# A change to a kernel

A Trainium2 kernel in raw Bass. Each change is traced through the code before it is run; then its result is given, and at the end why.

## The inputs

From the reference program:

~~~python
D_MODEL = 1024
BATCH = 1
SEQ = 1024
DEPTH = 1
DEC_BATCH = 1
DEC_SEQ = 32
PAST_LEN = 2048
CHUNK = 64
HEAD_DIM = 64
N_SB_HEADS = 8
N_SWA_HEADS = 8
N_SWA_KV_HEADS = 2
SWA_GROUP = N_SWA_HEADS // N_SWA_KV_HEADS
WINDOW = 128
N_BAND = WINDOW // CHUNK + 1
SB_BLOCK = 128
SB_WIDTH = N_SB_HEADS * HEAD_DIM
SWA_WIDTH = N_SWA_HEADS * HEAD_DIM
SWA_KV_WIDTH = N_SWA_KV_HEADS * HEAD_DIM
MIX_WIDTH = SB_WIDTH + SWA_WIDTH
IN_WIDTH = 3 * SB_WIDTH + SWA_WIDTH + 2 * SWA_KV_WIDTH
SPLITS = (SB_WIDTH, 2 * SB_WIDTH, 3 * SB_WIDTH, 3 * SB_WIDTH + SWA_WIDTH,
          3 * SB_WIDTH + SWA_WIDTH + SWA_KV_WIDTH)
N_KEYS = 128
N_EXPERTS = N_KEYS * N_KEYS
N_PEER_HEADS = 8
PEER_QUERY_DIM = 256
PEER_HALF = PEER_QUERY_DIM // 2
PEER_TOPK = 16
PEER_BLOCK = 128
RMS_EPS = 1e-6
kernel_name = 'stickbreak_swa_peer_streaming_step'
_drawn_inputs = setup_inputs
def setup_inputs(seed: int = 0) -> dict:
    key = jax.random.key(seed)
    ks = jax.random.split(key, 20)
    def nrm(k, shape, scale):
        return jax.random.normal(k, shape, jnp.float32) * scale
    return {
        'x_prompt': nrm(ks[0], (BATCH, SEQ, D_MODEL), 1.0),
        'x_sample': nrm(ks[1], (DEC_BATCH, DEC_SEQ, D_MODEL), 1.0),
        'cache_sb_k': nrm(ks[2], (DEPTH, DEC_BATCH, PAST_LEN, N_SB_HEADS, HEAD_DIM), 1.0),
        'cache_sb_v': nrm(ks[3], (DEPTH, DEC_BATCH, PAST_LEN, N_SB_HEADS, HEAD_DIM), 1.0),
        'cache_swa_k': nrm(ks[4], (DEPTH, DEC_BATCH, WINDOW, N_SWA_KV_HEADS, HEAD_DIM), 1.0),
        'cache_swa_v': nrm(ks[5], (DEPTH, DEC_BATCH, WINDOW, N_SWA_KV_HEADS, HEAD_DIM), 1.0),
        'norm_mix': 1.0 + nrm(ks[6], (DEPTH, D_MODEL), 0.1),
        'w_in': nrm(ks[7], (DEPTH, D_MODEL, IN_WIDTH), D_MODEL ** -0.5),
        'swa_sinks': nrm(ks[8], (DEPTH, N_SWA_HEADS), 1.0),
        'norm_sb_out': 1.0 + nrm(ks[9], (DEPTH, SB_WIDTH), 0.1),
        'norm_swa_out': 1.0 + nrm(ks[10], (DEPTH, SWA_WIDTH), 0.1),
        'w_out': nrm(ks[11], (DEPTH, MIX_WIDTH, D_MODEL), MIX_WIDTH ** -0.5),
        'norm_ffn': 1.0 + nrm(ks[12], (DEPTH, D_MODEL), 0.1),
        'w_peer_q': nrm(ks[13], (DEPTH, D_MODEL, N_PEER_HEADS * PEER_QUERY_DIM), D_MODEL ** -0.5),
        'peer_keys_1': nrm(ks[14], (DEPTH, N_KEYS, PEER_HALF), PEER_HALF ** -0.5),
        'peer_keys_2': nrm(ks[15], (DEPTH, N_KEYS, PEER_HALF), PEER_HALF ** -0.5),
        'peer_u': nrm(ks[16], (DEPTH, N_EXPERTS, D_MODEL), D_MODEL ** -0.5),
        'peer_v': nrm(ks[17], (DEPTH, N_EXPERTS, D_MODEL), 0.5),
        'norm_final': 1.0 + nrm(ks[18], (D_MODEL,), 0.1),
    }
def setup_inputs(seed=0):
    import zlib
    import numpy as np
    out = dict(_drawn_inputs(seed))
    spreads = {}
    factors = {}
    for name, (base, spread) in spreads.items():
        noise = np.random.default_rng([zlib.crc32(name.encode()), seed]).standard_normal(out[name].shape)
        drawn = base * np.exp(spread * noise) if base else spread * noise
        out[name] = __import__('jax').numpy.asarray(drawn.astype(out[name].dtype))
    for name, factor in factors.items():
        out[name] = (out[name] * factor).astype(out[name].dtype)
    return out
~~~

## The kernel

This version passes the check below. Parts that the changes do not touch are left out, as marked.

~~~python
from contextlib import ExitStack
import numpy as np
import concourse.bass as bass
from concourse import mybir
ALU = mybir.AluOpType
ACT = mybir.ActivationFunctionType
AXX = mybir.AxisListType.X
F32 = mybir.dt.float32
U32 = mybir.dt.uint32
P = 128
DM = 1024
DK = DM // P
SEQ = 1024
NT = SEQ // P
TS = 32
TOK = SEQ + TS
# ... lines 17 to 26 left out
PH = 8
TOPK = 16
# ... lines 29 to 31 left out
SCALE = HD ** -0.5
MASKED = -1e30
LOWEST = -3.0e38
PAIR_ROWS = [(a, TOPK // (a + 1)) for a in range(TOPK)]
# ... lines 36 to 41 stand in the diff
    before = (s[:, None] < s[None, :]).astype(np.float32)
    c = {
        "ident": np.eye(P, dtype=np.float32),
        "neg_suffix": -suffix,
        "neg_ones": -np.ones((P, P), np.float32),
        "visible": before,
        "hidden": np.tile((1 - before) * np.float32(MASKED), (1, 4)).astype(np.float32),
        "rank_iota": np.tile(np.arange(NCAND, dtype=np.float32), (P, 1)),
    }
    slopes = (2.0 ** (-8.0 * np.arange(1, NH + 1, dtype=np.float32) / NH)).astype(np.float32)
    q, k = np.arange(P), np.arange(2 * P) - P
    dist = np.abs(q[:, None] - k[None, :]).astype(np.float32)
    lo = (q // CHUNK) * CHUNK - WIN
    seen = (k[None, :] >= lo[:, None]) & (k[None, :] < lo[:, None] + WIN + CHUNK)
    bias = np.where(seen[:, None, :], -slopes[None, :, None] * dist[:, None, :], MASKED)
    first = np.where((k >= 0)[None, None, :], bias, MASKED)
# ... lines 58 to 63 stand in the diff
    nc.scalar.activation(work, mean, ACT.Ln)
    act.drain()
    return nc.scalar.activation(out, work, ACT.Exp, scale=-0.5)
def rsqrt_newton(nc, dve, mean, guess, work, out):
    nc.vector.tensor_tensor(work, guess, guess, ALU.mult)
    dve.drain()
    nc.vector.tensor_tensor(work, work, mean, ALU.mult)
    dve.drain()
    nc.vector.tensor_scalar(work, work, -0.5, 1.5, ALU.mult, ALU.add)
    dve.drain()
    return nc.vector.tensor_tensor(out, work, guess, ALU.mult)
def hold(engine, sem, value):
    engine.wait_ge(sem, value)
    engine.nop(nofuse=True)
# ... lines 78 to 81 left out
def projection_phase(nc, io):
    with ExitStack() as ctx:
        sb = lambda name, shape: ctx.enter_context(nc.sbuf_tensor(name, shape, F32))
        ps = lambda name, shape: ctx.enter_context(nc.psum_tensor(name, shape, F32))
        sem = lambda name: ctx.enter_context(nc.semaphore(name))
        ident = sb("p1_ident", [P, P])
        g_mix = sb("g_mix", [P, DK])
        x_in = sb("x_in", [P, 2, DM])
        squares = sb("squares", [P, 2, DM])
        stat = sb("p1_stat", [P, 2, 6])
        xnT = sb("xnT", [P, DK, TOK])
# ... lines 93 to 132 left out
        def _(sp):
            sp.dma_start(ident[:], io["ident"]).then_inc(s_const, 16)
            sp.dma_start(g_mix[:], io["norm_mix"].rearrange("o (k p) -> p (o k)", p=P),
                         allow_slow_non_contiguous=True).then_inc(s_const, 16)
            def load_x(t, s, pair, rows):
                sp.wait_ge(s_xnT, t + 1)
                src = io["x_prompt"][bass.ds(t * P, P), :] if rows == P else io["x_sample"]
                sp.dma_start(x_in[0:rows, s, :], src).then_inc(s_x[s], 16)
            tiles(sp, load_x)
            def load_w(c, s):
                src = io["w_in"].rearrange("(k p) n -> p k n", p=P)[:, :, bass.ds(c * P, P)]
                sp.dma_start(w[:, s, :, :], src).then_inc(s_w[s], 16)
            load_w(0, 0)
            load_w(1, 1)
            with sp.Fori(0, C_END // 2 - 1) as pair:
                for s in range(2):
                    sp.wait_ge(s_mm, pair * 2 + (s + 1))
                    load_w(pair * 2 + (s + 2), s)
        @block.scalar
        def _(act):
            act.preload_act_table_set("natural_log_exp_and_others")
            def square(t, s, pair, rows):
                act.wait_ge(s_x[s], (pair + 1) * 16)
# ... lines 156 to 161 left out
            act.sem_inc(s_evA, 2)
            def evacuate(c, s, pair, kv, lo):
                act.wait_ge(s_mm, c + 1)
                act.wait_ge(s_st[s], pair * 16)
                act.wait_ge(s_tr, {C_QSB: 2, C_QSW: 10, C_KVSW: 10}[lo] if kv is None or lo == C_KVSW else kv + 1)
                scale = SCALE if kv is None else 1.0
                nc.scalar.activation(stage[:, s, 0:512], acc[s][:, 0:512], ACT.Copy, scale=scale)
                nc.scalar.activation(stage[:, s, SEQ:TOK], acc[s][:, 1024:1024 + TS], ACT.Copy,
                                     scale=scale).then_inc(s_evA, 1)
            columns(act, [evacuate])
        @block.vector
        def _(dve):
            dve.sem_inc(s_xnT, 2)
            dve.wait_ge(s_const, 32)
            def normalise(t, s, pair, rows):
                dve.wait_ge(s_sq, t + 1)
                nc.vector.tensor_scalar(stat[0:rows, s, 1:2], stat[0:rows, s, 0:1], 1.0 / DM, EPS,
                                        ALU.mult, ALU.add).then_inc(s_mean, 1)
# ... lines 180 to 187 left out
                src = acc[s][:, 0:DM].rearrange("p (k t) -> p k t", k=DK)[:, :, 0:rows]
# ... lines 189 to 192 left out
            def evacuate(c, s, pair, kv, lo):
# ... lines 194 to 196 left out
                nc.vector.tensor_scalar(stage[:, s, 512:1024], acc[s][:, 512:1024],
                                        SCALE if kv is None else 1.0, None, ALU.mult).then_inc(s_evD, 1)
            def natural(c, s, pair, kv, lo):
# ... lines 200 to 202 left out
                dve.wait_ge(s_ns[s], (pair - lo // 2) * 32 if lo == C_KV else (C_QSW - C_KV) // 2 * 32)
                nc.vector.tensor_copy(nat[:, s, 0:NT, :], turn[:].rearrange("p (t n) -> p t n", t=NT))
                nc.vector.tensor_copy(nat[0:TS, s, NT, :], acc[s][0:TS, 1152:1280]).then_inc(s_nat, 1)
            columns(dve, [evacuate, natural])
        @block.tensor
        def _(pe):
# ... lines 209 to 217 left out
            pe.sem_inc(s_tr, 2)
            pe.wait_ge(s_xnT, 2 + NT + 1)
            def project(c, s, pair, kv, lo):
                pe.wait_ge(s_w[s], (pair + 1) * 16)
# ... lines 222 to 233 left out
            def turn_natural(c, s, pair, kv, lo):
# ... lines 235 to 241 left out
                nc.tensor.transpose(acc[s][0:TS, 1152:1280], stage[:, s, SEQ:TOK], ident[:]).then_inc(s_tr, 1)
            columns(pe, [project, turn_natural])
        @block.gpsimd
        def _(pool):
# ... lines 246 to 249 left out
            def store_natural(c, s, pair, kv, lo):
# ... lines 251 to 254 left out
                pool.dma_start(io["nat"][0:SEQ, col].rearrange("(t p) n -> p t n", p=P),
                               nat[:, s, 0:NT, :]).then_inc(s_ns[s], 16)
                pool.dma_start(io["nat"][SEQ:TOK, col], nat[0:TS, s, NT, :]).then_inc(s_ns[s], 16)
# ... lines 258 to 261 left out
def attention_phase(nc, io):
    with ExitStack() as ctx:
        sb = lambda name, shape: ctx.enter_context(nc.sbuf_tensor("at_" + name, shape, F32))
        ps = lambda name, shape: ctx.enter_context(nc.psum_tensor("at_" + name, shape, F32))
        sem = lambda name: ctx.enter_context(nc.semaphore(name))
        ident = sb("ident", [P, P])
# ... lines 268 to 296 left out
        xnT = sb("xnT_sb", [P, DK, P])
# ... lines 298 to 309 left out
        z = ps("z", [P, 4 * 512])
        o_sb = ps("o_sb", [P, 512])
        wide = ps("wide", [P, 1024])
        o_sw = ps("o_sw", [P, 512])
# ... lines 314 to 320 stand in the diff
            step(0, True)
            with engine.Fori(1, NT) as t:
                step(t, False)
        def key_blocks(engine, t, first, n, diagonal, earlier):
            def one(step, j):
                step(engine.snap(n), t, j)
                engine.reg_add(n, n, 1)
            one(diagonal, t)
            if not first:
                with engine.Fori(0, t) as back:
# ... lines 331 to 336 left out
        def _(sync):
# ... lines 338 to 344 left out
            for dst, src in loads:
                sync.dma_start(dst, src).then_inc(S["const"], 16)
            for k0, g in ((0, "norm_sb_out"), (4, "norm_swa_out")):
                sync.dma_start(g_out[:, k0:k0 + 4], io[g].rearrange("o (k p) -> p (o k)", p=P),
                               allow_slow_non_contiguous=True).then_inc(S["const"], 16)
            sync.wait_ge(S["zeroed"], 4)
            n = counter(sync)
            def load_k(n, t, j):
                hold(sync, S["z"], n + 1)
                j = tile_index(nc, j)
                src = io["projT"][4:8, :, bass.ds(j * P, P)].rearrange("c p t -> p c t")
                sync.dma_start(kT[:], src).then_inc(S["k"], 16)
            def tile(t, first):
                hold(sync, S["z"], sync.snap(n) + 1)
                for half in range(2):
                    rows = slice(half * HD, (half + 1) * HD)
                    src = io["projT"][0:4, rows, bass.ds(t * P, P)].rearrange("c p t -> p c t")
                    sync.dma_start(q_pad[rows, :, half, :], src).then_inc(S["q"], 16)
                hold(sync, S["q"], (t + 1) * 32)
                key_blocks(sync, t, first, n, load_k, load_k)
            tiles(sync, tile)
            load_k(sync.snap(n), 0, 0)
            def group(g):
                base = (3 - g) * 512
                hold(sync, S["ckT"], g * 2)
                sync.dma_start(cache_k[:], io["cache_sb_k"][bass.ds(base, 512), :].rearrange(
                    "(b s) c -> s b c", s=P)).then_inc(S["ck"], 16)
                hold(sync, S["cpv"], g + 1)
                sync.dma_start(cache_v[:], io["cache_sb_v"][bass.ds(base, 512), :].rearrange(
                    "(b s) c -> s b c", s=P)).then_inc(S["cv"], 16)
# ... lines 375 to 388 left out
            ):
                sync.dma_start(dst, src).then_inc(S["copies"], 16)
            sync.wait_ge(S["copies"], 160)
        @block.gpsimd
        def _(pool):
# ... lines 394 to 397 left out
            def load_v(n, t, j):
                hold(pool, S["pv"], n + 1)
                j = tile_index(nc, j)
                pool.dma_start(v_blk[:], io["nat"][bass.ds(j * P, P), SBW:2 * SBW]).then_inc(S["v"], 16)
            def load_halves(dst, c, t0, n_tok, sem):
                for half in range(2):
                    rows = slice(half * HD, (half + 1) * HD)
                    pool.dma_start(dst[rows, :, half, :], io["projT"][c:c + 4, rows, bass.ds(t0, n_tok)].rearrange(
                        "c p t -> p c t")).then_inc(sem, 16)
            def load_kw(dst, col, t0, n_tok, sem):
                for half in range(2):
                    rows = slice(half * HD, (half + 1) * HD)
                    pool.dma_start(dst[rows, :, col:col + n_tok], io["projT"][C_KVSW, :, bass.ds(t0, n_tok)].rearrange(
                        "(n d) t -> d n t", d=HD)).then_inc(sem, 16)
            def stores(t, rows, tokens):
                hold(pool, S["h"], t + 1)
                pool.dma_start(io["h"][tokens, :], h[0:rows, :]).then_inc(S["h_out"], 16)
# ... lines 415 to 422 stand in the diff
                load_halves(qw_pad, C_QSW, t * P, P, S["sw_in"])
                if first:
                    load_kw(kw, 0, 0, P, S["sw_in"])
                    load_kw(kw, P, 0, P, S["sw_in"])
                else:
                    load_kw(kw, 0, t * P - P, 2 * P, S["sw_in"])
                hold(pool, S["pvw"], t * 2)
                for b in range(2):
                    row = t * P + (b - 1) * P if not (first and b == 0) else 0
                    pool.dma_start(vw[:, b, :], io["nat"][bass.ds(row, P), 1152:1280]).then_inc(S["sw_in"], 16)
                hold(pool, S["h"], t)
                pool.dma_start(x_res[:], io["x_prompt"][bass.ds(t * P, P), :]).then_inc(S["x_in"], 16)
                key_blocks(pool, t, first, n, load_v, load_v)
                if first:
                    hold(pool, S["nm"], 2)
                    pool.dma_start(alibi[:].rearrange("p h k -> p (h k)"), io["alibi"][1]).then_inc(S["bias"], 16)
                stores(t, P, bass.ds(t * P, P))
# ... lines 440 to 451 left out
            pool.dma_start(x_res[0:TS, :], io["x_sample"]).then_inc(S["x_in"], 16)
# ... lines 453 to 457 left out
        def _(act):
            act.preload_act_table_set("natural_log_exp_and_others")
            n = counter(act)
            def softplus_part(src, ready, ready_n, done):
                hold(act, ready, ready_n)
                nc.scalar.activation(soft[0:src.shape[0], 0:src.shape[1]], src, ACT.Abs)
                act.drain()
                view = soft[0:src.shape[0], 0:src.shape[1]]
                nc.scalar.activation(view, view, ACT.Exp, scale=-1.0)
                act.drain()
                nc.scalar.activation(view, view, ACT.Ln, bias=1.0).then_inc(done, 1)
            def pair(n, t, j):
# ... lines 470 to 474 left out
            def window(u, f, rows, keys):
# ... lines 476 to 482 left out
                turned = wide[:].rearrange("p (k t) -> p k t", k=DK)
                if rows == P:
                    nc.scalar.activation(win_pT[:], turned, ACT.Copy).then_inc(S["pTe"], 1)
                else:
                    nc.scalar.activation(win_pT[:, 0:DK:2, 0:rows], turned[:, 0:DK:2, 0:rows], ACT.Copy)
                    nc.scalar.activation(win_pT[0:TS, 1:DK:2, 0:rows], turned[0:TS, 1:DK:2, 0:rows],
                                         ACT.Copy).then_inc(S["pTe"], 1)
            def tail(t, rows):
# ... lines 491 to 497 left out
                nc.scalar.activation(merged[0:rows, 0:512], o_sb[0:rows, :], ACT.Copy,
                                     scale=stat[0:rows, 5, 0:1]).then_inc(S["mA"], 1)
                act.wait_ge(S["h"], t + 1)
                nc.scalar.activation(junk[0:rows, :], h[0:rows, :], ACT.Square,
                                     accum_out=stat[0:rows, 0, 0:1]).then_inc(S["ssh"], 1)
                act.wait_ge(S["meanh"], t + 1)
                rsqrt_guess(nc, act, stat[0:rows, 1, 0:1], stat[0:rows, 2, 0:1],
# ... lines 505 to 514 stand in the diff
                    window(t * 2 + f, f, P, 2 * P)
                tail(t, P)
            tiles(act, tile)
            softplus_part(z[0:TS, 0:256], S["cz"], 1, S["cln"])
            act.wait_ge(S["ctri"], 1)
            nc.scalar.activation(probs[0:TS, 0:256], z[0:TS, 0:256], ACT.Exp).then_inc(S["ca"], 1)
            with act.Fori(1, 5) as g:
                act.wait_ge(S["tk"], g * 2 - 1)
                act.wait_ge(S["cz"], g)
                nc.scalar.activation(cache_kT[:, 0:2, :, :].rearrange("p b m s -> p (b m s)"), z[:, 1024:2048],
                                     ACT.Copy).then_inc(S["ckT"], 1)
                softplus_part(z[:, 0:1024], S["cz"], g + 1, S["cln"])
                act.wait_ge(S["ctri"], g + 1)
                act.wait_ge(S["cpv"], g)
                nc.scalar.activation(probs[:], z[:, 0:1024], ACT.Exp).then_inc(S["ca"], 1)
            act.wait_ge(S["kws_turn"], 1)
            act.wait_ge(S["qs_in"], N_QS * 16)
            nc.scalar.activation(kws[:, :, 0:WIN], wide[:, 0:256].rearrange("p (n s) -> p n s", n=2),
                                 ACT.Copy).then_inc(S["kws_copied"], 1)
# ... lines 534 to 537 left out
        def _(dve):
            dve.wait_ge(S["const"], 12 * 16)
# ... lines 540 to 544 left out
            def diagonal(n, t, j):
# ... lines 546 to 550 left out
                dve.drain()
                view = sp[:].rearrange("p (h q) -> p h q", h=NH)
                nc.vector.tensor_tensor(view, view, visible[:].unsqueeze(1).broadcast_to([P, NH, P]),
                                        ALU.mult).then_inc(S["sp"], 1)
            def earlier(n, t, j):
                dve.wait_ge(S["tri"], n + 1)
                nc.vector.tensor_tensor(later[:], later[:], sp[:], ALU.add)
                dve.drain()
                dve.wait_ge(S["ln"], n + 1)
                nc.vector.scalar_tensor_tensor(sp[:], z[:, bass.ds((n % 2) * 1024, 1024)], 0.0, soft[:],
                                               ALU.max, ALU.add).then_inc(S["sp"], 1)
            def window(u, f, rows, keys, bias):
                dve.wait_ge(S["zs"], u + 1)
                dve.wait_ge(S["tp"], u)
                scores = win_s[0:rows, :, 0:keys]
                nc.vector.tensor_tensor(scores, wide[0:rows, :].rearrange("p (h k) -> p h k", h=4)[:, :, 0:keys],
                                        bias, ALU.add)
                dve.drain()
                nc.vector.tensor_reduce(win[0:rows, 0, :], scores, AXX, ALU.max)
                dve.drain()
                nc.vector.tensor_tensor(win[0:rows, 1, :], win[0:rows, 0, :], sinks[0:rows, 4 * f:4 * f + 4], ALU.max)
                dve.drain()
                nc.vector.tensor_tensor(win[0:rows, 3, :], sinks[0:rows, 4 * f:4 * f + 4], win[0:rows, 1, :],
                                        ALU.subtract)
                nc.vector.tensor_scalar(win[0:rows, 2, :], win[0:rows, 1, :], -1.0, None, ALU.mult).then_inc(S["nm"], 1)
                dve.wait_ge(S["p"], u + 1)
                nc.vector.tensor_tensor(win[0:rows, 4, :], win[0:rows, 4, :], win[0:rows, 5, :], ALU.add)
                dve.drain()
                nc.vector.reciprocal(rden[0:rows, 4 * f:4 * f + 4], win[0:rows, 4, :])
            def tail(t, rows):
                hold(dve, S["pvw"], t * 2 + 2)
                hold(dve, S["pv"] if rows == P else S["cpv"], dve.snap(n) + 1 if rows == P else 5)
                dve.drain()
                nc.vector.tensor_tensor(
                    merged[0:rows, 512:1024].rearrange("p (h d) -> p h d", h=NH),
                    o_sw[0:rows, :].rearrange("p (h d) -> p h d", h=NH),
                    rden[0:rows, :].unsqueeze(2).broadcast_to([rows, NH, HD]), ALU.mult).then_inc(S["msw"], 1)
                dve.wait_ge(S["ssq"], t + 1)
                nc.vector.tensor_scalar(stat[0:rows, 1, :], stat[0:rows, 0, :], 1.0 / 512, EPS,
                                        ALU.mult, ALU.add).then_inc(S["mean2"], 1)
                dve.wait_ge(S["guess2"], t + 1)
                rsqrt_newton(nc, dve, stat[0:rows, 1, :], stat[0:rows, 3, :], stat[0:rows, 4, :], stat[0:rows, 5, :])
                dve.drain()
                nc.vector.tensor_scalar(merged[0:rows, 512:1024], merged[0:rows, 512:1024], stat[0:rows, 5, 1:2],
                                        None, ALU.mult).then_inc(S["mB"], 1)
                dve.wait_ge(S["tm"], t + 1)
                nc.vector.tensor_tensor(mergedT[:, :, 0:rows],
                                        wide[:].rearrange("p (k t) -> p k t", k=DK)[:, :, 0:rows],
                                        g_out[:].unsqueeze(2).broadcast_to([P, DK, rows]), ALU.mult).then_inc(S["mTe"], 1)
                dve.wait_ge(S["op"], t + 1)
                dve.wait_ge(S["x_in"], t * 16 + 16)
                dve.wait_ge(S["h_out"], t * 16)
                nc.vector.tensor_tensor(h[0:rows, :], wide[0:rows, :], x_res[0:rows, :], ALU.add).then_inc(S["h"], 1)
                dve.wait_ge(S["ssh"], t + 1)
                nc.vector.tensor_scalar(stat[0:rows, 1, 0:1], stat[0:rows, 0, 0:1], 1.0 / DM, EPS,
                                        ALU.mult, ALU.add).then_inc(S["meanh"], 1)
# ... lines 607 to 609 left out
                dve.drain()
                dve.wait_ge(S["xn_out"], t * 16)
                nc.vector.scalar_tensor_tensor(xn[0:rows, :], h[0:rows, :], stat[0:rows, 5, 0:1], g_ffn[0:rows, :],
                                               ALU.mult, ALU.mult).then_inc(S["xn"], 1)
            def tile(t, first):
                key_blocks(dve, t, first, n, diagonal, earlier)
                if not first:
                    dve.wait_ge(S["bias"], 16)
                for f in range(2):
# ... lines 619 to 626 stand in the diff
            nc.vector.scalar_tensor_tensor(sp[0:TS, 0:256], z[0:TS, 0:256], 0.0, soft[0:TS, 0:256], ALU.max, ALU.add)
            dve.drain()
            view = sp[0:TS, 0:256].rearrange("p (h q) -> p h q", h=NH)
            own = visible[0:TS, 0:TS].unsqueeze(1).broadcast_to([TS, NH, TS])
            nc.vector.tensor_tensor(view, view, own, ALU.mult).then_inc(S["csp"], 1)
            dve.drain()
            nc.vector.tensor_copy(later[0:TS, 0:256], sp[0:TS, 0:256])
            dve.drain()
            with dve.Fori(1, 5) as g:
                dve.wait_ge(S["tk"], g * 2)
                dve.wait_ge(S["cz"], g)
                nc.vector.tensor_copy(cache_kT[:, 2:4, :, :].rearrange("p b m s -> p (b m s)"),
                                      wide[:]).then_inc(S["ckT"], 1)
                dve.wait_ge(S["ctri"], g)
                dve.wait_ge(S["cln"], g + 1)
                nc.vector.scalar_tensor_tensor(sp[:], z[:, 0:1024], 0.0, soft[:], ALU.max, ALU.add).then_inc(S["csp"], 1)
                hold(dve, S["ctri"], g + 1)
                for b in range(4):
                    dve.drain()
                    nc.vector.tensor_tensor(later[:, 0:256], later[:, 0:256], sp[:, b * 256:(b + 1) * 256], ALU.add)
                dve.drain()
# ... lines 648 to 651 left out
        def _(pe):
            pe.wait_ge(S["const"], 12 * 16)
            n = counter(pe)
            def scores(n):
# ... lines 656 to 661 left out
            def pair(n, diagonal):
# ... lines 663 to 724 left out
            for name in ("z", "tri", "pv"):
                pe.sem_inc(S[name], 1)
            scores(0)
            def tile(t, first):
                key_blocks(pe, t, first, n, lambda n, t, j: pair(n, True), lambda n, t, j: pair(n, False))
                pe.wait_ge(S["sw_in"], 8 * 16 if first else t * 96 + 128)
                pe.wait_ge(S["xTe"], t)
                for f in range(2):
                    window(t * 2 + f, f, P, (P, P), qw_pad, kw, vw)
                tail(t, P)
# ... lines 735 to 740 left out
            last.then_inc(S["cz"], 1)
            pe.wait_ge(S["csp"], 1)
# ... lines 743 to 748 left out
            last.then_inc(S["ctri"], 1)
            pe.wait_ge(S["ca"], 1)
# ... lines 751 to 754 left out
            last.then_inc(S["cpv"], 1)
            with pe.Fori(1, 5) as g:
                pe.wait_ge(S["ck"], g * 16)
                for b in range(4):
                    dst = z[:, 1024 + b * 512:1536 + b * 512] if b < 2 else wide[:, (b - 2) * 512:(b - 1) * 512]
                    for m in range(4):
                        last = nc.tensor.transpose(dst[:, m * P:(m + 1) * P], cache_k[:, b, m * P:(m + 1) * P], ident[:])
                    if b % 2:
                        last.then_inc(S["tk"], 1)
                pe.wait_ge(S["ckT"], g * 2)
# ... lines 765 to 769 left out
                last.then_inc(S["cz"], 1)
                pe.wait_ge(S["csp"], g + 1)
# ... lines 772 to 780 left out
                last.then_inc(S["ctri"], 1)
                pe.wait_ge(S["ca"], g + 1)
                pe.wait_ge(S["cv"], g * 16)
# ... lines 784 to 789 left out
                last.then_inc(S["cpv"], 1)
            for kv in range(2):
                last = nc.tensor.transpose(wide[:, kv * P:(kv + 1) * P],
                                           kws_in[:, kv, :, :].rearrange("p a d -> p (a d)"), ident[:])
            last.then_inc(S["kws_turn"], 1)
            pe.wait_ge(S["kws_copied"], 1)
            for f in range(2):
                window(NT * 2 + f, f, TS, (WIN, TS), qws_pad, kws, vws)
            tail(NT, TS)
def expert_phase(nc, io):
    with ExitStack() as ctx:
        def sb(name, shape, dt=F32):
            return ctx.enter_context(nc.sbuf_tensor("ex_" + name, shape, dt))
# ... lines 803 to 808 stand in the diff
        keys = sb("keys", [P, 2, QH])
        keysT = sb("keysT", [P, 2, NKEY])
        xT = sb("xT", [P, DK, P])
        q = sb("q", [P, 2 * QH])
        qT = sb("qT", [P, 2, P])
        cut = sb("cut", [P, 2, NKEY])
        val = sb("val", [P, 2, TOPK])
        ind = sb("ind", [P, 2, TOPK], U32)
        indf = sb("indf", [P, 2, TOPK])
        row = sb("row", [P, TOPK])
        cand = sb("cand", [P, 2, NCAND])
        cand_cut = sb("cand_cut", [P, NCAND])
        best = sb("best", [P, TOPK])
        pos = sb("pos", [P, TOPK], U32)
        posf = sb("posf", [P, TOPK])
        pick = sb("pick", [P, TOPK, NCAND])
        idxf = sb("idxf", [P, TOPK])
        gate = sb("gate", [P, TOPK])
        soft = sb("soft", [P, 3])
# ... lines 828 to 833 stand in the diff
        act_hid = sb("act_hid", [P, 2, TOPK])
        weight = sb("weight", [P, 2, TOPK])
        diag = sb("diag", [P, 2, TOPK, P])
        x_tok = sb("x_tok", [P, DM])
        h = sb("h", [P, DM])
        y = sb("y", [P, DM])
        y_out = sb("y_out", [P, DM])
        stat = sb("stat", [P, 6])
        y_acc = ps("y_acc", [P, DM])
        x_ps = ps("x_ps", [P, DM])
# ... lines 844 to 850 stand in the diff
        S_V = [sem(f"v_row{i}") for i in range(RING)]
        DOT0 = RING
        VMM0 = RING + TOPK
# ... lines 854 to 868 stand in the diff
                sync.dma_start(dst, src).then_inc(S["const"], 16)
            def load_xT(t):
                hold(sync, S["q"], t * PH)
# ... lines 872 to 878 stand in the diff
                sync.dma_start(h[0:rows, :], io["h"][tokens, :]).then_inc(S["h_in"], 16)
            def store(t, rows, dst):
                hold(sync, S["y_out"], t + 1)
                sync.dma_start(dst, y_out[0:rows, :]).then_inc(S["y_stored"], 16)
# ... lines 883 to 887 left out
            with sync.Fori(1, NT) as t:
                load_x(t, P, bass.ds(t * P, P))
                load_xT(t + 1)
                store(t - 1, P, prompt[bass.ds(t * P - P, P), :])
                load_h(t, P, bass.ds(t * P, P))
            load_x(NT, TS, slice(SEQ, TOK))
            store(NT - 1, P, prompt[SEQ - P:SEQ, :])
            load_h(NT, TS, slice(SEQ, TOK))
            store(NT, TS, io["y_sample"].rearrange("a t d -> (a t) d"))
# ... lines 897 to 916 stand in the diff
            def route_queries(m):
                act.wait_ge(S["q"], m + 1)
                nc.scalar.activation(q[:], q_ps[:, 0:2 * QH], ACT.Copy).then_inc(S["qe"], 1)
                act.wait_ge(S["qt"], m + 1)
                nc.scalar.activation(qT[:].rearrange("p f t -> p (f t)"), qT_ps[:, 0:2 * P],
                                     ACT.Copy).then_inc(S["qTe"], 1)
            def route_gates(m):
                act.wait_ge(S["best"], m + 1)
                nc.scalar.activation(gate[:], best[:], ACT.Exp, bias=soft[:, 0:1],
                                     accum_out=soft[:, 1:2]).then_inc(S["gate_exp"], 1)
            act.sem_inc(S["qe"], 1)
            act.wait_ge(S["keys_turn"], 1)
            nc.scalar.activation(keysT[:].rearrange("p f n -> p (f n)"), qT_ps[:, 0:2 * NKEY],
                                 ACT.Copy).then_inc(S["keys_copied"], 1)
# ... lines 931 to 955 stand in the diff
                act.wait_ge(S["mean"], t + 1)
                rsqrt_guess(nc, act, stat[0:rows, 1:2], stat[0:rows, 2:3], stat[0:rows, 3:4]).then_inc(S["guess"], 1)
            tiles(act, tile)
        @block.vector
# ... lines 960 to 966 stand in the diff
                dve.drain()
                for v, r, o, w in zip(values, rest, out, where):
                    nc.vector.max_index(w[:, 0:8], o[:, 0:8], v)
                    nc.vector.match_replace(r, o[:, 0:8], v, LOWEST)
                dve.drain()
                for r, o in zip(rest, out):
                    nc.vector.max(o[:, 8:16], r)
                dve.drain()
                for r, o, w in zip(rest, out, where):
                    nc.vector.max_index(w[:, 8:16], o[:, 8:16], r)
                dve.drain()
            def route(m):
# ... lines 979 to 982 left out
                dve.drain()
                nc.vector.tensor_scalar(row[:], indf[:, 0, :], float(NKEY), None, ALU.mult)
                dve.drain()
# ... lines 986 to 996 left out
                dve.drain()
                top16([cand[:, 0, :]], [cand_cut[:]], [best], [pos])
                nc.vector.tensor_scalar(soft[:, 0:1], best[:, 0:1], -1.0, None, ALU.mult).then_inc(S["best"], 1)
                nc.vector.tensor_copy(posf[:], pos[:])
                dve.drain()
# ... lines 1002 to 1004 left out
                dve.drain()
                nc.vector.tensor_tensor(pick[:], pick[:], cand[:, 1, :].unsqueeze(1).broadcast_to(full), ALU.mult)
                dve.drain()
                nc.vector.tensor_reduce(idxf[:], pick[:], AXX, ALU.add)
                dve.drain()
                nc.vector.tensor_copy(idx_all[:, bass.ds(m * TOPK, TOPK)], idxf[:])
                dve.wait_ge(S["gate_exp"], m + 1)
                nc.vector.reciprocal(soft[:, 2:3], soft[:, 1:2])
                dve.drain()
                nc.vector.tensor_scalar(gate_all[:, bass.ds(m * TOPK, TOPK)], gate[:], soft[:, 2:3], None,
# ... lines 1015 to 1038 stand in the diff
                dve.wait_ge(S["squares"], t + 1)
                nc.vector.tensor_scalar(stat[0:rows, 1:2], stat[0:rows, 0:1], 1.0 / DM, EPS,
                                        ALU.mult, ALU.add).then_inc(S["mean"], 1)
                dve.wait_ge(S["guess"], t + 1)
                rsqrt_newton(nc, dve, stat[0:rows, 1:2], stat[0:rows, 3:4], stat[0:rows, 4:5], stat[0:rows, 5:6])
                dve.drain()
                nc.vector.scalar_tensor_tensor(y_out[0:rows, :], y[0:rows, :], stat[0:rows, 5:6], g_final[0:rows, :],
                                               ALU.mult, ALU.mult).then_inc(S["y_out"], 1)
            tiles(dve, tile)
# ... lines 1048 to 1054 stand in the diff
            pe.wait_ge(S["keys_copied"], 1)
            def route(m, t, head):
                pe.wait_ge(S["xT"], t * 16 + 16)
                pe.wait_ge(S["qe"], m + 1)
                for k in range(DK):
                    last = nc.tensor.matmul(q_ps[:, 0:2 * QH], xT[:, k, :], w_q[:, k, bass.ds(head * 2 * QH, 2 * QH)],
                                            start=(k == 0), stop=(k == DK - 1))
                last.then_inc(S["q"], 1)
                pe.wait_ge(S["qe"], m + 2)
                for f in range(2):
                    last = nc.tensor.transpose(qT_ps[:, f * P:(f + 1) * P], q[:, f * QH:(f + 1) * QH], ident[:])
                last.then_inc(S["qt"], 1)
                pe.wait_ge(S["qTe"], m + 1)
                pe.wait_ge(S["routed"], m + 1)
                for f in range(2):
                    last = nc.tensor.matmul(s_ps[:, f * NKEY:(f + 1) * NKEY], qT[:, f, :], keysT[:, f, :],
                                            start=True, stop=True)
# ... lines 1072 to 1092 stand in the diff
    "y_prompt": (1, SEQ, DM), "y_sample": (1, TS, DM),
    "sb_k_prompt": (1, 1, SEQ, NH, HD), "sb_v_prompt": (1, 1, SEQ, NH, HD),
    "swa_k_prompt": (1, 1, WIN, 2, HD), "swa_v_prompt": (1, 1, WIN, 2, HD),
    "sb_k_sample": (1, 1, TS, NH, HD), "sb_v_sample": (1, 1, TS, NH, HD),
# ... lines 1097 to 1116 left out
def kernel(**inputs):
# ... lines 1118 to 1121 left out
    io = {n: nc.dram_tensor(n, a.shape, F32, kind="ExternalInput").ap() for n, a in arrays.items()}
    for n, shape in OUTPUTS.items():
        io[n] = nc.dram_tensor(f"out_{n}", shape, F32, kind="ExternalOutput").ap()
    for n, shape in SCRATCH.items():
        io[n] = nc.dram_tensor(f"scratch_{n}", shape, F32, kind="Internal").ap()
# ... lines 1127 to 1130 left out
~~~

## The check

Each version is built for the chip and then run in the instruction-level simulator with its race detector on. The run must end, and the outputs must be finite and agree with the reference within bounds. A version can fail by a data race, a semaphore race, a deadlock, NaN or inf, wrong values, a read of memory that it has not written, or a refusal by the build. The simulator fills memory that was never written with NaN and refuses most reads of bytes that still belong to an earlier tile.

## Change 1, to the kernel above

~~~diff
--- before.py
+++ after.py
@@ -36,6 +36,8 @@
 NCAND = sum(n for _, n in PAIR_ROWS)
 RING = 8
 SLOTS = PH * TOPK
+COPIES = P // TS
+PART = TOPK // COPIES
 def constants():
     s = np.arange(P)
     suffix = (s[:, None] >= s[None, :]).astype(np.float32)
@@ -58,6 +60,7 @@
     c["alibi"] = np.stack([first, bias]).astype(np.float32).reshape(2, P, NH * 2 * P)
     qs, ks = np.arange(TS), np.arange(WIN + TS) - WIN
     dist = np.abs(qs[:, None] - ks[None, :]).astype(np.float32)
+    c["fold"] = np.tile(np.eye(TS, dtype=np.float32), (P // TS, 1))
     c["alibi_sample"] = (-slopes[None, :, None] * dist[:, None, :]).astype(np.float32).reshape(TS, -1)
     return c
 def rsqrt_guess(nc, act, mean, work, out):
@@ -314,7 +317,7 @@
         names = """const zeroed q qs_in k v vs_in ks_in z ln sp tri a pv sw_in bias
                    zs nm p tp pTe pvw msw ssq mean2 guess2 mA mB tm mTe op h ssh meanh guessh
                    xn tx xTe x_in h_out xn_out xT_out
-                   ck cv tk ckT cz cln csp ctri ca cpv kws_turn kws_copied copies xT_zero""".split()
+                   ck cv tk ckT cz cln csp ctri ca cpv kws_turn kws_copied copies""".split()
         S = {n: sem("a_" + n) for n in names}
         block = ctx.enter_context(nc.Block())
         def tiles(engine, step):
@@ -415,8 +418,6 @@
                 hold(pool, S["xn"], t + 1)
                 pool.dma_start(io["xn2"][tokens, :], xn[0:rows, :]).then_inc(S["xn_out"], 16)
                 hold(pool, S["xTe"], t + 1)
-                if rows < P:
-                    hold(pool, S["xT_zero"], 1)
                 pool.dma_start(io["xn2T"][t, :, :], xnT[:].rearrange("p k t -> p (k t)")).then_inc(S["xT_out"], 16)
             def tile(t, first):
                 hold(pool, S["zs"], t * 2)
@@ -505,10 +506,13 @@
                             stat[0:rows, 3, 0:1]).then_inc(S["guessh"], 1)
                 act.wait_ge(S["tx"], t + 1)
                 act.wait_ge(S["xT_out"], t * 16)
-                if rows < P:
-                    act.wait_ge(S["xT_zero"], 1)
-                nc.scalar.activation(xnT[:, :, 0:rows], wide[:].rearrange("p (k t) -> p k t", k=DK)[:, :, 0:rows],
-                                     ACT.Copy).then_inc(S["xTe"], 1)
+                turned = wide[:].rearrange("p (k t) -> p k t", k=DK)[:, :, 0:rows]
+                if rows == P:
+                    nc.scalar.activation(xnT[:], turned, ACT.Copy).then_inc(S["xTe"], 1)
+                else:
+                    nc.scalar.activation(xnT[:].rearrange("p k (c t) -> p k c t", c=COPIES),
+                                         turned.unsqueeze(2).broadcast_to([P, DK, COPIES, TS]),
+                                         ACT.Copy).then_inc(S["xTe"], 1)
             def tile(t, first):
                 key_blocks(act, t, first, n, pair, pair)
                 for f in range(2):
@@ -619,8 +623,6 @@
                     window(t * 2 + f, f, P, 2 * P, alibi[:, 4 * f:4 * f + 4, :])
                 tail(t, P)
             tiles(dve, tile)
-            dve.wait_ge(S["xT_out"], NT * 16)
-            nc.vector.memset(xnT[:], 0.0).then_inc(S["xT_zero"], 1)
             nc.vector.memset(later[:], 0.0)
             dve.drain()
             dve.wait_ge(S["cln"], 1)
@@ -803,6 +805,7 @@
         ps = lambda name, shape: ctx.enter_context(nc.psum_tensor("ex_" + name, shape, F32))
         sem = lambda name: ctx.enter_context(nc.semaphore("e_" + name))
         ident = sb("ident", [P, P])
+        fold = sb("fold", [P, TS])
         iota = sb("iota", [P, NCAND])
         g_final = sb("g_final", [P, DM])
         w_q = sb("w_q", [P, DK, PH * 2 * QH])
@@ -828,6 +831,7 @@
         idx_all = sb("idx_all", [P, (NT + 1) * SLOTS], U32)
         gate_all = sb("gate_all", [P, (NT + 1) * SLOTS])
         idx = sb("idx", [P, 2, TOPK], U32)
+        idx_sample = sb("idx_sample", [P, 2, TOPK], U32)
         u_row = sb("u_row", [P, RING, DM])
         v_row = sb("v_row", [P, RING, DM])
         hid = sb("hid", [P, 2, TOPK])
@@ -844,7 +848,7 @@
         q_ps = ps("q_ps", [P, 512])
         qT_ps = ps("qT_ps", [P, 512])
         s_ps = ps("s_ps", [P, 512])
-        names = """idx const keys_turn keys_copied xT q qe qt qTe scores best gate_exp routed
+        names = """idx shared const keys_turn keys_copied xT q qe qt qTe scores best gate_exp routed
                    dot gelu weight diag vmm x_in x_ps h_in y_zero y squares mean guess y_out y_stored""".split()
         S = {n: sem(n) for n in names}
         S_U = [sem(f"u_row{i}") for i in range(RING)]
@@ -854,15 +858,24 @@
         block = ctx.enter_context(nc.Block())
         def tiles(engine, tile):
             with engine.Fori(0, NT) as t:
-                tile(t, P, True)
-            tile(NT, TS, False)
-        def units(engine, t, unit):
-            with engine.Fori(0, PH // 2) as pair:
+                tile(t, P)
+            tile(NT, TS)
+        def units(engine, t, rows, unit):
+            if rows == P:
+                with engine.Fori(0, PH // 2) as pair:
+                    for e in range(2):
+                        unit(t * PH + pair * 2 + e, e, pair * 2 + e)
+            else:
                 for e in range(2):
-                    unit(t * PH + pair * 2 + e, e, pair * 2 + e)
+                    unit(t * PH + e, e, None)
+        def share(table, e, c):
+            per_head = table[c * TS:(c + 1) * TS, NT * SLOTS:].rearrange("p (h k) -> p h k", h=PH)
+            return per_head[:, 4 * e:4 * e + 4, c * PART:(c + 1) * PART]
+        def shared(table, e, c):
+            return table[c * TS:(c + 1) * TS, e, :].rearrange("p (h k) -> p h k", h=4)
         @block.sync
         def _(sync):
-            for dst, src in ((ident[:], io["ident"]), (iota[:], io["rank_iota"]),
+            for dst, src in ((ident[:], io["ident"]), (fold[:], io["fold"]), (iota[:], io["rank_iota"]),
                              (g_final[:], io["norm_final"].partition_broadcast(P)),
                              (keys[:, 0, :], io["peer_keys_1"]), (keys[:, 1, :], io["peer_keys_2"]),
                              (w_q[:], io["w_peer_q"].rearrange("(k p) n -> p k n", p=P))):
@@ -872,7 +885,8 @@
                 sync.dma_start(xT[:].rearrange("p k t -> p (k t)"), io["xn2T"][t, :, :]).then_inc(S["xT"], 16)
             def load_x(t, rows, tokens):
                 hold(sync, S["x_ps"], t)
-                sync.dma_start(x_tok[0:rows, :], io["xn2"][tokens, :]).then_inc(S["x_in"], 16)
+                for first in range(0, P, rows):
+                    sync.dma_start(x_tok[first:first + rows, :], io["xn2"][tokens, :]).then_inc(S["x_in"], 16)
             def load_h(t, rows, tokens):
                 if not isinstance(t, int) or t > 0:
                     hold(sync, S["y_stored"], t * 16)
@@ -897,20 +911,24 @@
             sync.wait_ge(S["y_stored"], (NT + 1) * 16)
         @block.gpsimd
         def _(pool):
-            def tile(t, rows, routes):
+            def tile(t, rows):
                 def unit(u, e, head):
-                    hold(pool, S["routed"], u + 2)
-                    nc.gpsimd.tensor_copy(idx[0:rows, e, :], idx_all[0:rows, bass.ds(u * TOPK, TOPK)]).then_inc(S["idx"], 1)
-                    hold(pool, S["idx"], u + 1)
+                    if rows == P:
+                        hold(pool, S["routed"], u + 2)
+                        nc.gpsimd.tensor_copy(idx[:, e, :], idx_all[:, bass.ds(u * TOPK, TOPK)]).then_inc(S["idx"], 1)
+                        hold(pool, S["idx"], u + 1)
+                    else:
+                        hold(pool, S["shared"], 1)
+                    rows_of = idx if rows == P else idx_sample
                     for table, ring, landed, free, credits in (("peer_u", u_row, S_U, "dot", DOT0),
                                                                ("peer_v", v_row, S_V, "vmm", VMM0)):
                         for k in range(TOPK):
                             hold(pool, S[free], u * TOPK + (k + 1 + credits - RING))
                             pool.indirect_dma_start(
-                                ring[0:rows, k % RING, :], None, io[table],
-                                bass.IndirectOffsetOnAxis(ap=idx[0:rows, e, k:k + 1], axis=0),
+                                ring[:, k % RING, :], None, io[table],
+                                bass.IndirectOffsetOnAxis(ap=rows_of[:, e, k:k + 1], axis=0),
                             ).then_inc(landed[k % RING], 16)
-                units(pool, t, unit)
+                units(pool, t, rows, unit)
             tiles(pool, tile)
         @block.scalar
         def _(act):
@@ -931,25 +949,25 @@
             with act.Fori(0, PH) as head:
                 route_queries(head)
                 route_gates(head)
-            def tile(t, rows, routes):
-                act.wait_ge(S["x_in"], t * 16 + 16)
+            def tile(t, rows):
+                act.wait_ge(S["x_in"], t * 16 + (16 if rows == P else 16 * COPIES))
                 act.wait_ge(S["dot"], t * SLOTS + DOT0)
-                nc.scalar.activation(x_ps[0:rows, :], x_tok[0:rows, :], ACT.Copy).then_inc(S["x_ps"], 1)
+                nc.scalar.activation(x_ps[:], x_tok[:], ACT.Copy).then_inc(S["x_ps"], 1)
                 def unit(u, e, head):
-                    if routes:
+                    if rows == P:
                         route_queries(u + PH)
                     act.wait_ge(S["dot"], u * TOPK + (TOPK + DOT0))
-                    nc.scalar.activation(act_hid[0:rows, e, :], hid[0:rows, e, :], ACT.Gelu).then_inc(S["gelu"], 1)
+                    nc.scalar.activation(act_hid[:, e, :], hid[:, e, :], ACT.Gelu).then_inc(S["gelu"], 1)
                     act.wait_ge(S["vmm"], u * TOPK + (VMM0 - TOPK))
                     act.wait_ge(S["weight"], u + 1)
                     for k in range(TOPK):
-                        made = nc.scalar.activation(diag[0:rows, e, k, 0:rows], ident[0:rows, 0:rows], ACT.Copy,
-                                                    scale=weight[0:rows, e, k:k + 1])
+                        made = nc.scalar.activation(diag[:, e, k, 0:rows], (ident if rows == P else fold)[:], ACT.Copy,
+                                                    scale=weight[:, e, k:k + 1])
                         if k % 4 == 3:
                             made.then_inc(S["diag"], 1)
-                    if routes:
+                    if rows == P:
                         route_gates(u + PH)
-                units(act, t, unit)
+                units(act, t, rows, unit)
                 act.wait_ge(S["y"], t + 1)
                 nc.scalar.activation(y_out[0:rows, :], y[0:rows, :], ACT.Square,
                                      accum_out=stat[0:rows, 0:1]).then_inc(S["squares"], 1)
@@ -960,7 +978,7 @@
         def _(dve):
             dve.sem_inc(S["dot"], DOT0)
             dve.sem_inc(S["routed"], 1)
-            dve.wait_ge(S["const"], 6 * 16)
+            dve.wait_ge(S["const"], 7 * 16)
             def top16(values, rest, out, where):
                 for v, o in zip(values, out):
                     nc.vector.max(o[:, 0:8], v)
@@ -1015,24 +1033,37 @@
                                         ALU.mult).then_inc(S["routed"], 1)
             with dve.Fori(0, PH) as head:
                 route(head)
-            def tile(t, rows, routes):
+            def tile(t, rows):
+                if rows < P:
+                    for e in range(2):
+                        for c in range(COPIES):
+                            nc.vector.tensor_copy(shared(idx_sample, e, c), share(idx_all, e, c))
+                    dve.drain()
+                    dve.sem_inc(S["shared"], 1)
                 dve.drain()
                 nc.vector.memset(y_acc[0:rows, :], 0.0).then_inc(S["y_zero"], 1)
                 hold(dve, S["x_ps"], t + 1)
                 def unit(u, e, head):
                     for k in range(TOPK):
                         dve.wait_ge(S_U[k % RING], u * 32 + (k // RING + 1) * 16)
-                        slot = u_row[0:rows, k % RING, :]
-                        nc.vector.tensor_tensor_reduce(slot, slot, x_ps[0:rows, :], 1.0, 0.0, ALU.mult, ALU.add,
-                                                       hid[0:rows, e, k:k + 1]).then_inc(S["dot"], 1)
+                        slot = u_row[:, k % RING, :]
+                        nc.vector.tensor_tensor_reduce(slot, slot, x_ps[:], 1.0, 0.0, ALU.mult, ALU.add,
+                                                       hid[:, e, k:k + 1]).then_inc(S["dot"], 1)
                     hold(dve, S["gelu"], u + 1)
-                    nc.vector.tensor_tensor(weight[0:rows, e, :], act_hid[0:rows, e, :],
-                                            gate_all[0:rows, bass.ds(u * TOPK, TOPK)], ALU.mult).then_inc(S["weight"], 1)
-                    if routes:
+                    if rows == P:
+                        nc.vector.tensor_tensor(weight[:, e, :], act_hid[:, e, :],
+                                                gate_all[:, bass.ds(u * TOPK, TOPK)], ALU.mult).then_inc(S["weight"], 1)
+                    else:
+                        for c in range(COPIES):
+                            nc.vector.tensor_tensor(shared(weight, e, c), shared(act_hid, e, c),
+                                                    share(gate_all, e, c), ALU.mult)
+                        dve.drain()
+                        dve.sem_inc(S["weight"], 1)
+                    if rows == P:
                         route(u + PH)
-                units(dve, t, unit)
+                units(dve, t, rows, unit)
                 dve.wait_ge(S["h_in"], t * 16 + 16)
-                dve.wait_ge(S["vmm"], t * SLOTS + (SLOTS + VMM0))
+                dve.wait_ge(S["vmm"], t * SLOTS + ((SLOTS if rows == P else 2 * TOPK) + VMM0))
                 nc.vector.tensor_tensor(y[0:rows, :], y_acc[0:rows, :], h[0:rows, :], ALU.add)
                 dve.drain()
                 dve.sem_inc(S["y"], 1)
@@ -1048,7 +1079,7 @@
         @block.tensor
         def _(pe):
             pe.sem_inc(S["vmm"], VMM0)
-            pe.wait_ge(S["const"], 6 * 16)
+            pe.wait_ge(S["const"], 7 * 16)
             for f in range(2):
                 last = nc.tensor.transpose(qT_ps[:, f * NKEY:(f + 1) * NKEY], keys[:, f, :], ident[:])
             last.then_inc(S["keys_turn"], 1)
@@ -1072,21 +1103,21 @@
                 last.then_inc(S["scores"], 1)
             with pe.Fori(0, PH) as head:
                 route(head, 0, head)
-            def tile(t, rows, routes):
+            def tile(t, rows):
                 hold(pe, S["y_zero"], t + 1)
                 def unit(u, e, head):
-                    if routes:
+                    if rows == P:
                         route(u + PH, t + 1, head)
                     for k in range(TOPK):
                         if k % 4 == 0:
                             pe.wait_ge(S["diag"], u * 4 + (k // 4 + 1))
-                        (pe.wait_ge if rows == P else lambda *a: hold(pe, *a))(S_V[k % RING], u * 32 + (k // RING + 1) * 16)
+                        pe.wait_ge(S_V[k % RING], u * 32 + (k // RING + 1) * 16)
                         for b in range(2):
-                            last = nc.tensor.matmul(y_acc[0:rows, b * 512:(b + 1) * 512], diag[0:rows, e, k, 0:rows],
-                                                    v_row[0:rows, k % RING, b * 512:(b + 1) * 512],
+                            last = nc.tensor.matmul(y_acc[0:rows, b * 512:(b + 1) * 512], diag[:, e, k, 0:rows],
+                                                    v_row[:, k % RING, b * 512:(b + 1) * 512],
                                                     start=False, stop=True, skip_group_check=True)
                         last.then_inc(S["vmm"], 1)
-                units(pe, t, unit)
+                units(pe, t, rows, unit)
             tiles(pe, tile)
 PHASES = [projection_phase, attention_phase, expert_phase]
 OUTPUTS = {
~~~

### Trace

1. Hunks in order.
 - `COPIES = P // TS` = 4, `PART = TOPK // COPIES` = 4.
 - `c["fold"]`: four stacked 32x32 identities, [128, 32].
 - Attention: semaphore `xT_zero`, its two waits and DVE's `memset(xnT)` with the wait before it are removed. ACT's sample copy now fills all 128 columns of `xnT` by broadcast.
 - Expert: new SBUF `fold`, `idx_sample`; new semaphore `shared`; `units` gets `rows`; helpers `share` and `shared`; `const` count 6 to 7.
 - `load_x` issues four DMAs for the sample tile. Gathers, dots, gelu, diag and matmuls use all 128 partitions, with two sample units instead of eight.
 - DVE: copies into `idx_sample`, four partial weight products, new `vmm` bound. PE: contraction over 128 partitions, and `hold` becomes `pe.wait_ge` in the sample tile.

2. `xnT` in attention. The output `p k (c t)` is [128, 8, 4, 32] and the input is `turned` [128, 8, 32], unsqueezed and broadcast with a zero step over c. It has partitions plus three free dims, within the 4-D operand form. The PSUM source is legal for ScalarE. The bytes read are columns 0:32 of each k, those the old copy read after `tx`. Every byte of `xnT` is written, so the store of the full tile reads no stale columns and the memset is not needed. The overwrite of tile 7's data is still behind `act.wait_ge(S["xT_out"], t * 16)` with t = 8, which is 128. The pool store waits `xTe >= 9`.

3. Did the removed DVE wait also protect `memset(later)`? PE reads `later` in the key-block work of tile 7. DVE's `tail(7)` waits `pv`, then `tm >= 8` and `op >= 8`, which PE increments in its tail after those pairs. PE matmuls complete in program order as the Trainium skill states under TensorE, so the reads are over. The `op` wait closes it. All printed uses of `xT_zero` disappear together.

4. Constants. The sync loop now lists ident, fold, iota, g_final, two keys and w_q: seven DMAs, 112. DVE and PE wait 7*16. ACT reads `fold` only after `keys_turn`, incremented by PE after its `const` wait. `io["fold"]` comes from `arrays`, whose construction is left out; the printed `c["fold"]` joins the same dictionary as `ident`.

5. Routing of tile 8. `xn2T[8]` now has column c*32+t equal to token t. `route` for m = 64..71 therefore gives partition c*32+t the scores of token t, in all four quadrants alike. These routes are still made during prompt tile 7 through `route(u + PH)`, whose last m is 63+8 = 71. `tiles` passes NT = 8, TS last, so the `rows == P` condition equals the old `routes`.

6. Slot split. `share(table, e, c)` takes rows c*32..c*32+31, columns 1024:1152 viewed as [32, 8, 16], heads 4e..4e+3 and ranks 4c..4c+3: [32, 4, 4]. `shared` views the 16 slots of unit e as [32, 4, 4]. For c = 0, e = 0 the heads are 0..3 and ranks 0..3; for c = 3, e = 1 they are heads 4..7 and ranks 12..15. The 4*2*16 = 128 (head, rank) pairs of a token appear exactly once. `gate_all` uses the same map, so index and gate agree. Every column of `idx_sample` and `weight` is written. The copies are U32 to U32, and expert numbers are below 16384, exact in fp32 too.

7. Order for `idx_sample`. The `idx_all` write in `route(71)` is followed on DVE by a reciprocal, a drain and the `gate_all` write; tile 7 then has further drains in its y path. The copies follow, then `dve.drain()` and `dve.sem_inc(S["shared"], 1)`. The pool holds `shared >= 1` before its first sample gather. Could this deadlock? DVE reaches tile 8 needing only the gathers of tile 7, which the pool issued earlier without `shared`. No cycle arises.

8. Counters in the sample tile, u = 64 and 65.
 - Ring U: `S_U` wait 64*32+16 = 2064 at k = 0; 64 prompt units give 2048, and the first new gather gives 2064. At u = 65, k = 15 it is 2080+32 = 2112, the total.
 - Pool credit at u = 64, k = 0: dot >= 1024+1+8-8 = 1025. The counter starts at 8, so 1017 dots must be done. The previous user of slot 0 is dot number 1017 (unit 63, k = 8). Correct.
 - V ring: vmm >= 1024+1+24-8 = 1041, less 24 is 1017 matmul pairs, the same reasoning.
 - diag: waits 257..264, with four increments in each of two units.
 - weight: waits 65, 66; one `sem_inc` each after a drain, so all four products have landed.
 - Final `vmm`: 1024+32+24 = 1080, the start value 24 plus 1056 pairs. Equal.

9. `x_in`. Four DMAs of [32, 1024] at rows 0, 32, 64, 96 share a semaphore. Several DMAs in flight make intermediate values meaningless, but ACT waits 8*16+64 = 192, the full total, so all have landed. They are issued after `x_ps >= 8`, hence after ACT passed the 128 wait and read `x_tok`. No earlier wait can be met by them. `x_ps` is rewritten after dot >= 1024+8, all prompt dots. Both then span 128 written partitions.

10. Reuse of buffers. `diag[e]` for unit 64 is rewritten after vmm >= 1024+24-16 = 1032, meaning 1008 pairs, units 0..62. Slot 0 was last used by unit 62. Unit 65 similarly needs unit 63. `hid` and `act_hid` keep their gelu and dot handshakes. DVE rewrites `weight[e]` after gelu of u, which ACT issues after the diag copies of u-1 in its FIFO; this order is that of the prompt path.

11. Matmul. `diag[:, e, k, 0:32]` is [128, 32], with rows c*32+t holding weight at column t. `v_row` is [128, 512]. The output `y_acc[0:32]` sums the four copies' contributions, which is the token's sum. The bank is zeroed over rows 0:32 before `y_zero`; with no start flag on these matmuls, adding to zero and overwriting agree. One bank per matmul. The y addition and store keep rows 0:32, the right values.

12. Is dropping `hold` on `S_V` a race? The gather feeds the moving operand of a matmul directly after the wait, and the prompt tile uses this same `pe.wait_ge` with the same 128-row operands. The old K = 32 form, which used `hold`, is gone. The skill permits pulling a weight load ahead. At k = 0, 4, 8, 12 the `diag` wait precedes the `S_V` wait, so a wait carried by the matmul alone could leave the weight read less protected. How the builder places the waits is not visible, and fp32 matmuls load their own weights. Some doubt stays here, no failure shown.

13. Legality and space. DVE pairs start in the same quadrant 32c, so no two-quadrant hang. ScalarE reads SBUF `fold` with an SBUF [128, 1] scale. Growth is 128+128 bytes; the buffers sum to about 188 KiB, under 208. PSUM is unchanged at seven banks.

14. Weighing: values, counts, initialised bytes and orders all close. The riskiest new access is PE's 128-row read of `v_row` and `diag` in the sample tile, closed by the `S_V` wait and the `diag` wait quoted. The forecast is a pass, with small doubts about the unseen `arrays` line and the static waits on PE.

Verdict before the run: it passes the check (chance of passing: 86 in 100).

### Result

The version passed the check.

## Why change 1 passed

A near version failed with a data race:

~~~text
RaceCondition: Serialization hazard (Pool instruction with Q7 core 2 reading SBUF partitions 32-47 then Pool instruction with Q7 core 0 reading SBUF partitions 32-47): the earlier instruction completes at semaphore $211 >= 2048 and engine Pool has only waited for $211 >= 2032 when the current instruction issues; two Q7 cores both reading, or both writing, the same 16 SBUF partitions at the same time can corrupt data and hang the Pool engine (seen on trn2 hardware). Make the Pool engine wait for the earlier instruction's completion before it issues the current one.
Earlier instruction:
[cut]
~~~

From that version to this one:

~~~diff
--- before.py
+++ after.py
@@ -832,4 +832,5 @@
         gate_all = sb("gate_all", [P, (NT + 1) * SLOTS])
         idx = sb("idx", [P, 2, TOPK], U32)
+        idx_sample = sb("idx_sample", [P, 2, TOPK], U32)
         u_row = sb("u_row", [P, RING, DM])
         v_row = sb("v_row", [P, RING, DM])
@@ -848,5 +849,5 @@
         qT_ps = ps("qT_ps", [P, 512])
         s_ps = ps("s_ps", [P, 512])
-        names = """idx const keys_turn keys_copied xT q qe qt qTe scores best gate_exp routed
+        names = """idx shared const keys_turn keys_copied xT q qe qt qTe scores best gate_exp routed
                    dot gelu weight diag vmm x_in x_ps h_in y_zero y squares mean guess y_out y_stored""".split()
         S = {n: sem(n) for n in names}
@@ -918,8 +919,6 @@
                         hold(pool, S["idx"], u + 1)
                     else:
-                        hold(pool, S["routed"], (NT + 1) * PH + 1)
-                        for c in range(COPIES):
-                            nc.gpsimd.tensor_copy(shared(idx, e, c), share(idx_all, e, c)).then_inc(S["idx"], 1)
-                        hold(pool, S["idx"], NT * PH + (e + 1) * COPIES)
+                        hold(pool, S["shared"], 1)
+                    rows_of = idx if rows == P else idx_sample
                     for table, ring, landed, free, credits in (("peer_u", u_row, S_U, "dot", DOT0),
                                                                ("peer_v", v_row, S_V, "vmm", VMM0)):
@@ -928,5 +927,5 @@
                             pool.indirect_dma_start(
                                 ring[:, k % RING, :], None, io[table],
-                                bass.IndirectOffsetOnAxis(ap=idx[:, e, k:k + 1], axis=0),
+                                bass.IndirectOffsetOnAxis(ap=rows_of[:, e, k:k + 1], axis=0),
                             ).then_inc(landed[k % RING], 16)
                 units(pool, t, rows, unit)
@@ -1036,4 +1035,10 @@
                 route(head)
             def tile(t, rows):
+                if rows < P:
+                    for e in range(2):
+                        for c in range(COPIES):
+                            nc.vector.tensor_copy(shared(idx_sample, e, c), share(idx_all, e, c))
+                    dve.drain()
+                    dve.sem_inc(S["shared"], 1)
                 dve.drain()
                 nc.vector.memset(y_acc[0:rows, :], 0.0).then_inc(S["y_zero"], 1)
~~~

The easiest place to break was the regrouping of indices for the sample tile, in 32-partition pieces.

The near version did it on Pool: `nc.gpsimd.tensor_copy(shared(idx, e, c), share(idx_all, e, c))`. At c = 1 the operands start at partition 32, so Q7 core 0 serves 32-47, while a gather whose index operand starts at 0 uses core 2 there. The message states the rule: two cores must not both read the same 16 partitions without a completion wait.

Its numbers fit a unit 63 `peer_v` gather with k from 8 to 15 (likely; semaphore 211 is not named). 64 units times 32 give 2048. The last credit, `vmm` >= 1040, proves 1016 pairs, so only 2032 on those slots. The hold on `routed` followed unit 63's dots, not its `v_row` gathers.

This version copies on DVE, `nc.vector.tensor_copy(shared(idx_sample, e, c), share(idx_all, e, c))`. Pool only holds `shared` and gathers from `rows_of[:, e, k:k + 1]`, starting at 0. The prompt copy `idx[:, e, :]` also starts at 0, so there the core map agrees. Moreover, DVE raises `shared` after tile 7's `vmm` wait of 896+128+24 = 1048, that is 1024 pairs, so every prompt gather has landed.

On a chip. No chip run of this version is shown, and a pass in the simulator leaves that open.

The trace in hindsight. Steps 6 to 8 carried the forecast: the index split, the `shared` handshake and the ring counts all recount correctly. Step 7 found who writes `idx_sample` and that Pool waits for it. It did not ask which Q7 core serves which partitions, nor why the copies sit on DVE, and that is the risk the near run exposes.

The result settles step 12's doubt about `pe.wait_ge` and the unseen `arrays` line of step 4 for the simulator only. Steps 3, 4 and 12 rested partly on left-out lines or unseen builder behaviour.

To carry over. When a Pool compute instruction is split into pieces that start at partitions other than 0, check which Q7 core serves each 16 partitions against the Pool instructions, gathers included, whose completion Pool has not yet waited for.
